# A change to a kernel

A Trainium2 kernel in Tile. Each change is traced through the code before it is run; then its result is given, and at the end why.

## The inputs

From the reference program:

~~~python
D_MODEL = 1024
BATCH = 1
SEQ = 512
DEPTH = 1
GRID_W = 64
NA_HEADS = 16
NA_HEAD_DIM = 64
ATTN_W = NA_HEADS * NA_HEAD_DIM
WIN_R = 8
WIN_C = 16
SSD_EXPAND = 2
D_INNER = SSD_EXPAND * D_MODEL
SSD_HEAD_DIM = 64
SSD_HEADS = D_INNER // SSD_HEAD_DIM
SSD_GROUPS = 8
HEADS_PER_GROUP = SSD_HEADS // SSD_GROUPS
D_STATE = 128
CONV_K = 5
CHUNK = 128
CONV_CH = D_INNER + 2 * SSD_GROUPS * D_STATE
NORM_GROUP = D_INNER // SSD_GROUPS
D_FF = 4 * D_MODEL
N_BRANCH = 2
N_IN = 3 * ATTN_W + D_INNER + CONV_CH + 2 * SSD_HEADS + N_BRANCH * D_MODEL
DN_ALPHA = (2 * DEPTH) ** 0.25
DN_BETA = (8 * DEPTH) ** -0.25
LN_EPS = 1e-5
RMS_EPS = 1e-5
kernel_name = "hybrid_natten_ssd_deepnorm_encoder"
~~~

The reference program's inputs, by name, type and shape:

~~~text
x: float32 [1, 512, 1024]
ln0_g: float32 [1024]
ln0_b: float32 [1024]
w_in: float32 [1, 1024, 11328]
conv_w: float32 [1, 5, 4096]
conv_b: float32 [1, 4096]
a_log: float32 [1, 2, 32]
dt_bias: float32 [1, 2, 32]
d_skip: float32 [1, 32]
ssd_norm_w: float32 [1, 2048]
rpb: float32 [1, 16, 15, 31]
w_attn_br: float32 [1, 1024, 1024]
w_ssd_br: float32 [1, 2048, 1024]
b_gate: float32 [1, 2048]
w_o: float32 [1, 1024, 1024]
ln1_g: float32 [1, 1024]
ln1_b: float32 [1, 1024]
w_ff1: float32 [1, 1024, 4096]
w_ff2: float32 [1, 4096, 1024]
ln2_g: float32 [1, 1024]
ln2_b: float32 [1, 1024]
~~~

## The kernel

This version passes the check below. Parts that the changes do not touch are left out, as marked.

~~~python
import heapq
import random
from contextlib import ExitStack
import numpy as np
import concourse.bass as bass
import concourse.tile as tile
from concourse import mybir
from concourse._compat import with_exitstack
F32 = mybir.dt.float32
F32R = mybir.dt.float32r
I32 = mybir.dt.int32
AF = mybir.ActivationFunctionType
ALU = mybir.AluOpType
PSUM = bass.MemoryType.PSUM
DRAM = bass.MemoryType.DRAM
P = 128
S = 512
D = 1024
NT = S // P
KD = D // P
D_INNER = 2048
D_FF = 4096
NH = 16
HD = 64
GW = 64
G = 8
HPG = 4
SH = 32
CT = 32
OFF_Q, OFF_K, OFF_V, OFF_Z = 0, 1024, 2048, 3072
OFF_X, OFF_B, OFF_C, OFF_DT, OFF_G = 5120, 7168, 8192, 9216, 9280
ALPHA = 2.0 ** 0.25
EPS = 1e-5
RPB_W = 48
BANKS = {"mm": 2, "tr": 2, "cb": 1, "yd": 1, "so": 2}
PC_CW = 0
PC_CB = PC_CW + CT * 5
PC_BG = PC_CB + CT
PC_NW = PC_BG + 16
# ... lines 40 to 43 left out
PC_N = PC_B1 + KD
CC_ID = 0
CC_TF = 128
CC_TB = 256
CC_MI = 384
CC_M0 = 640
CC_N = 896
NUDGES = ((265225, 0.01), (410045, 0.001), (566648, 0.0005), (745606, 0.0005), (658272, 0.001), (17203, 0.0005),
          (943025, 0.0005), (429358, 0.001), (235890, 0.0005), (366213, 0.001))
XN_ENG = (("DVE", "DVE"),) * 4
LN0_BANKS = (("tr", "tr", "yd", "so"), ("tr", "tr", "yd", "tr"))
WDT = ("DVE", 0.66)
W0_ENG = lambda nc: (nc.gpsimd, nc.vector, nc.gpsimd, nc.vector)
HMB_ENG = (("ACT", "DVE") * 4, ("DVE",) * KD)
class Plan:
    LAT = {"PE": 0.18, "DVE": 0.06, "ACT": 0.06, "POOL": 0.06, "SP": 0.0}
    TABLE = 1.28
    def __init__(self, tags):
        self.tags, self.ops, self.tiles = tags, [], {}
    class Tile:
        def __init__(self, plan, name, tag, make):
            self.name, self.tag, self.make, self.ap, self.users = name, tag, make, None, []
            plan.tiles[name] = self
        def __call__(self):
            if self.ap is None:
                self.ap = self.make()
            return self.ap
    def tile(self, name, tag, pool, shape, dtype):
        return Plan.Tile(self, name, tag, lambda: pool.tile(shape, dtype, tag=tag, bufs=self.tags[tag],
                                                            name=name))
    def have(self, name, tag, ap):
        t = Plan.Tile(self, name, tag, None)
        t.ap = ap
        return t
    def op(self, engine, us, fn, r=(), w=(), lock=False, table=None, filler=False, at=0.0):
        self.ops.append(dict(i=len(self.ops), e=engine, us=us, fn=fn, r=list(r), w=list(w), lock=lock,
                             table=table, filler=filler, at=at))
    def order(self, nudges=()):
# ... lines 82 to 101 left out
            o["tiles"] = sorted({k[0] for k in o["r"] + o["w"] if k[0] in self.tiles})
            for t in o["tiles"]:
# ... lines 104 to 139 left out
        left = {t: len(u) for t, u in users.items()}
        held = set()
# ... lines 142 to 150 left out
        ready_at = [o["at"] for o in ops]
        waiting = [i for i in range(n) if not deg[i]]
        ready = {e: [] for e in engines}
        for i in waiting:
# ... lines 155 to 170 left out
                for x in ops[i]["tiles"]:
# ... lines 172 to 185 left out
                    for x in o["tiles"]:
# ... lines 187 to 198 left out
                for x in o["tiles"]:
# ... lines 200 to 227 left out
        at = {i: p for p, i in enumerate(order)}
        pred = [set(p) for p in self.pred]
        slots = {g: [None] * c for g, c in self.tags.items()}
        for i in order:
            for x in ops[i]["tiles"]:
# ... lines 233 to 247 left out
        for _ in range(n):
# ... lines 249 to 275 left out
    def issue(self):
        for i in self.order(NUDGES):
            self.ops[i]["fn"]()
@with_exitstack
def encoder_layer(ctx, tc, x, w_in, w_attn_br, w_ssd_br, w_o, w_ff1, w_ff2, pcols, rows64,
                  d_skip, ln_rows, rpb_pad, consts, lmask, out, dbg=None):
    nc = tc.nc
    def dump(name, ap):
        if dbg is not None and name in dbg:
            nc.sync.dma_start(dbg[name], ap)
    cp = ctx.enter_context(tc.tile_pool(name="cp", bufs=1))
    wp = ctx.enter_context(tc.tile_pool(name="wp", bufs=2))
    dp = ctx.enter_context(tc.tile_pool(name="dp", bufs=1, space=DRAM))
    psx = ctx.enter_context(tc.tile_pool(name="psx", bufs=1, space=PSUM))
    def split_weights(parts, nk, ncol, name, hi, lo, eng=nc.vector, pool=None, after=None):
        st = (pool or wp).tile([P, nk, ncol], F32, tag="ws", name=f"ws_{name}")
        c = 0
        for src, r0, c0, n in parts:
            nc.sync.dma_start(
                st[:, :, c : c + n],
                src[r0 : r0 + nk * P, c0 : c0 + n].rearrange("(k p) c -> p k c", p=P),
            )
            c += n
        hk = nk // 2
        for i, k in enumerate((slice(0, hk), slice(hk, nk))):
            with tc.issue_after(after[i]) if after else ExitStack():
                nc.scalar.activation(hi[:, k], st[:, k], AF.Copy)
            (eng[i] if isinstance(eng, tuple) else eng).tensor_tensor(out=lo[:, k], in0=st[:, k], in1=hi[:, k].bitcast(F32),
                              op=ALU.subtract)
        return hi, lo
    def weights(parts, nk, ncol, name, eng=nc.vector, pool=None, after=None):
        hi = (pool or wp).tile([P, nk, ncol], F32R, tag="wh", name=f"wh_{name}")
        lo = (pool or wp).tile([P, nk, ncol], F32R, tag="wl", name=f"wl_{name}")
        return split_weights(parts, nk, ncol, name, hi, lo, eng, pool, after)
    def mm3(o, lh, ll, rh, rl, start, stop):
        nc.tensor.matmul(o, lh, rh, start=start, stop=False)
        nc.tensor.matmul(o, ll, rh, start=False, stop=False)
        nc.tensor.matmul(o, lh, rl, start=False, stop=stop)
    def rsqrt(pool, v, n, name, keep=None, eng=nc.vector):
        vh = pool.tile([P, n], F32, tag="rs_v", bufs=2, name=f"rs_v_{name}")
        eng.tensor_scalar(out=vh, in0=v, scalar1=EPS, scalar2=None, op0=ALU.add)
        vn = pool.tile([P, n], F32, tag="rs_n", bufs=2, name=f"rs_n_{name}")
        eng.tensor_scalar(out=vn, in0=vh, scalar1=-0.5, scalar2=None, op0=ALU.mult)
        y = pool.tile([P, n], F32, tag="rs_y", bufs=2, name=f"rs_y_{name}") if keep is None else keep
        eng.tensor_scalar(out=y.bitcast(I32), in0=vh.bitcast(I32), scalar1=-0.5,
                                scalar2=float(0x5F3759DF), op0=ALU.mult, op1=ALU.add)
        t = pool.tile([P, n], F32, tag="rs_t", bufs=2, name=f"rs_t_{name}")
        for _ in range(3):
# ... lines 324 to 336 left out
    def layer_norm_core(pool, src, dst, name, keep=None):
        st = pool.tile([P, 2, 6], F32, tag="ln_st", bufs=2, name=f"ln_st_{name}")
        for j in range(2):
            nc.vector.bn_stats(st[:, j, :], src[:, j * 512 : (j + 1) * 512])
        mv, y = keep or (pool.tile([P, 2], F32, tag="ln_mv", bufs=2, name=f"ln_mv_{name}"), None)
        nc.vector.bn_aggr(mv, st)
        r = rsqrt(pool, mv[:, 1:2], 1, name, y)
        nc.vector.tensor_scalar(out=dst, in0=src, scalar1=mv[:, 0:1], scalar2=r, op0=ALU.subtract,
                                op1=ALU.mult)
    hpool = tc.tile_pool(name="hT", bufs=1, reuse_waits="tile")
    xpool = hpool.__enter__()
    hTh = xpool.tile([P, KD, S], F32R, name="hTh")
    hTl = xpool.tile([P, KD, S], F32R, name="hTl")
    ysacc = xpool.tile([P, KD, S], F32, name="ysacc")
    gc = tc.tile_pool(name="gc", bufs=1, reuse_waits="tile")
    gcp = gc.__enter__()
    sb = tc.tile_pool(name="sb", bufs=1, reuse_waits="tile")
    sbp = sb.__enter__()
    ge = tc.tile_pool(name="ge", bufs=1, side="right", reuse_waits="tile")
    gep = ge.__enter__()
    cst = cp.tile([P, CC_N], F32, name="cst")
    pc = cp.tile([P, PC_N], F32, name="pc")
# ... lines 359 to 361 left out
    ones = gcp.tile([P, P], F32, name="ones")
    nc.vector.memset(ones, 1.0)
    eps = cp.tile([P, 1], F32, name="eps")
    nc.vector.memset(eps, EPS)
    warm = cp.tile([P, 1], F32, name="warm")
    nc.scalar.activation(warm, eps, AF.Sqrt)
    def to_channels(xn, t0, nt, gcol, bcol, dsth, dstl, pool, name):
        for k in range(KD):
            tp = psx.tile([P, nt, P], F32, tag="tr", bufs=BANKS["tr"], name=f"tp_{name}_{k}")
            for t in range(nt):
                nc.tensor.transpose(tp[:, t, :], xn[t][:, k * P : (k + 1) * P], ident)
            v = pool.tile([P, nt * P], F32, tag="tc_v", bufs=2, name=f"tc_{name}_{k}")
            nc.scalar.activation(v, tp, AF.Identity, bias=pc[:, bcol + k : bcol + k + 1],
                                 scale=pc[:, gcol + k : gcol + k + 1])
            sl = slice(t0 * P, (t0 + nt) * P)
            nc.vector.tensor_copy(dsth[:, k, sl], v)
            nc.vector.tensor_tensor(out=dstl[:, k, sl], in0=v, in1=dsth[:, k, sl].bitcast(F32),
                                    op=ALU.subtract)
    def project(ps, w, col, width=P):
        wh, wl = w
        for k in range(KD):
            mm3(ps, wh[:, k, col : col + width], wl[:, k, col : col + width], hTh[:, k, :],
                hTl[:, k, :], k == 0, k == KD - 1)
    def by_dir(t, c, g):
        return t[:, c, :].rearrange("p (d h) -> p d h", d=2)[:, :, g * HPG : (g + 1) * HPG]
# ... lines 387 to 391 left out
    def bank(name, tag, shape):
        return plan.tile(name, tag, psx, shape, F32)
    def local(name, tag, shape, dtype=F32):
        return plan.tile(name, tag, sbp, shape, dtype)
    def slab(name, parts, nk, ncol, engs):
        ws = plan.tile(f"ws_{name}", "ws", wp, [P, nk, ncol], F32)
        wh = plan.tile(f"wh_{name}", "wh", wp, [P, nk, ncol], F32R)
        wl = plan.tile(f"wl_{name}", "wl", wp, [P, nk, ncol], F32R)
        c = 0
        keys = []
        for j, (src, r0, c0, n) in enumerate(parts):
# ... lines 403 to 409 left out
        for i, (k, eng) in enumerate(zip((slice(0, hk), slice(hk, nk)), engs)):
# ... lines 411 to 416 left out
        return wh, wl
    def load(key, us, dst, source, at=0.0):
        op("SP", us, lambda: nc.sync.dma_start(dst() if callable(dst) else dst, source),
           r=() if key[0] in (xts[0].name, xts[1].name) else [("behind", 0)], w=[key], at=at)
    xts = [plan.tile(f"xt{t}", "bc", sbp, [P, D], F32) for t in range(NT)]
    xns = [plan.tile(f"xn{t}", "gt", gep, [P, D], F32) for t in range(NT)]
    def load_x(t):
        load((xts[t].name, 0), 1.5, xts[t], x[t * P : (t + 1) * P, :],
             4.6 if t > 1 else 0.0)
# ... lines 426 to 433 left out
    sts = [gcp.tile([P, 2, 6], F32, name=f"ln0_st{t}") for t in range(NT)]
    mv = cp.tile([P, NT, 2], F32, name="ln0_mv")
    rs = cp.tile([P, NT, 2], F32, name="ln0_rs")
    lv = gcp.tile([P, NT, 2], F32, name="ln0_v")
# ... lines 438 to 454 left out
        def newton(pr=pr, vh=vh, nv=nv, y=y):
            v_.reciprocal(y, vh)
            v_.tensor_tensor(out=vh, in0=y, in1=y, op=ALU.mult)
            v_.tensor_tensor(out=vh, in0=vh, in1=nv, op=ALU.mult)
            v_.scalar_tensor_tensor(out=y, in0=vh, scalar=1.5, in1=y, op0=ALU.add, op1=ALU.mult)
            v_.scalar_tensor_tensor(out=rs[:, pr, 1], in0=mv[:, pr, 0], scalar=-1.0, in1=y,
                                    op0=ALU.mult, op1=ALU.mult)
# ... lines 462 to 473 left out
    ws_dt = plan.tile("ws_dt", "cv", sbp, [P, KD, 64], F32)
    wh_dt = plan.tile("wh_dt", "cv", sbp, [P, KD, 64], F32R)
    wl_dt = plan.tile("wl_dt", "cv", sbp, [P, KD, 64], F32R)
# ... lines 477 to 484 left out
    nb0 = gcp.tile([P, KD], F32, name="nb0")
    op("DVE", 0.1, lambda: v_.tensor_scalar(out=nb0, in0=pc[:, PC_B0 : PC_B0 + KD], scalar1=-1.0,
                                            scalar2=None, op0=ALU.mult), r=[("pc", 0)], w=[("nb0", 0)])
    for half in range(2):
# ... lines 489 to 492 left out
                def f_tp(t=t, i=i, tpx=tpx, xn=xns[2 * half + t]):
                    for k in (2 * i, 2 * i + 1):
                        nc.tensor.transpose(tpx()[:, k % 2, t, :], xn()[:, k * P : (k + 1) * P], ident)
                op("PE", 0.25, f_tp, r=[(xns[2 * half + t].name, i // 2), ("ident", 0)],
                   w=[(tpx.name, t)])
        for k in range(KD):
# ... lines 499 to 504 left out
            hb_ = plan.tile(f"hmb{half}_{k}", "t1", sbp, [P, 2, 256], F32)
# ... lines 506 to 527 left out
    r64 = gcp.tile([P, 2, 64], F32, name="r64")
    load(("r64", 0), 0.2, r64, rows64.partition_broadcast(P), 5.0)
    msk = gcp.tile([P, HPG, P], I32, name="msk")
    load(("msk", 0), 0.8, msk, lmask, 5.0)
    dsk = gcp.tile([P, SH], F32, name="dsk")
    load(("dsk", 0), 0.1, dsk, d_skip.partition_broadcast(P), 5.0)
    dt = gcp.tile([P, NT, 64], F32, name="dt")
    amd = gcp.tile([P, NT, 64], F32, name="amd")
    eacs = gcp.tile([P, NT, 64], F32, name="eacs")
    dec = gcp.tile([P, NT, 64], F32, name="dec")
    wst = gcp.tile([P, NT, 64], F32, name="wst")
    ea = gcp.tile([P, 64], F32, name="ea")
    acs_d = dp.tile([G, NT, 2, HPG, P], F32, name="acs_d")
    dtT = plan.tile("dtT", "t2", sbp, [P, 2, 256], F32)
    acsT = plan.tile("acsT", "t2", sbp, [P, 2, 256], F32)
    tpd = bank("tp_dt", "tr", [P, NT, 64])
    scr = plan.tile("dts", "hst", sbp, [P, NT, 2, 256], F32)
    f2 = "p c h -> p (c h)"
    def s64(i):
        return scr().rearrange("p a b f -> p (a b) f")[:, i, :].rearrange("p (c h) -> p c h", c=NT)
    def flat(i):
        return scr().rearrange("p a b f -> p (a b) f")[:, i, :]
    XB, AB, RR, SS, PP, AD = range(6)
    def vop(us, f, r, w, lock=True):
        op("DVE", us, f, r=[(scr.name, q) if isinstance(q, int) else q for q in r],
           w=[(scr.name, q) if isinstance(q, int) else q for q in w], lock=lock)
    def aop(us, f, r, w, table=None):
        op("ACT", us, f, r=[(scr.name, q) if isinstance(q, int) else q for q in r],
           w=[(scr.name, q) if isinstance(q, int) else q for q in w], table=table)
    aop(0.6, lambda: a_.activation(dtT()[:64].rearrange("p a b -> p (a b)"), dtps()[:64], AF.Copy),
        [(dtps.name, 0), (dtps.name, 1)], [(dtT.name, 0)])
    def f_tpd():
        for c in range(NT):
            nc.tensor.transpose(tpd()[:, c, :], dtT()[:64, c // 2, (c % 2) * P : (c % 2 + 1) * P],
                                ident[:64, :64])
# ... lines 563 to 604 left out
    def f_pcs():
        nc.tensor.matmul(pcs()[:, 0, :, 0:32], tri_f, s64(AD)[:, :, 0:32], start=True, stop=True)
        nc.tensor.matmul(pcs()[:, 0, :, 32:64], tri_b, s64(AD)[:, :, 32:64], start=True, stop=True)
        nc.tensor.matmul(pcs()[:, 1], ones, s64(AD), start=True, stop=True)
# ... lines 609 to 611 left out
        def f_acsT(d=d, tri=tri, pt=pt):
            for c in range(NT):
                nc.tensor.matmul(pt()[:32, c * P : (c + 1) * P], s64(AD)[:, c, 32 * d : 32 * d + 32],
                                 tri, start=True, stop=True)
# ... lines 616 to 630 left out
    def project_ops(ps, w, col, half=None):
        wh, wl = w
        sl = slice(0, S) if half is None else slice(half * 256, (half + 1) * 256)
        hk = (0, 1) if half is None else (half,)
        for k in range(KD):
            op("PE", 0.69 if half is None else 0.37, lambda k=k: mm3(
                ps()[:, sl], wh()[:, k, col : col + P], wl()[:, k, col : col + P], hTh[:, k, sl],
                hTl[:, k, sl], k == 0, k == KD - 1),
               r=[(wh.name, k // 4), (wl.name, k // 4)] + [(n, k, q) for n in ("hTh", "hTl") for q in hk],
               w=[(ps.name, half or 0)], filler=True)
    def conv(g, i, ps, ct):
        acc = local(f"cv{g}_{i}", "cv", [P, S])
        def tap(j):
            return pc[:, PC_CW + ct * 5 + j : PC_CW + ct * 5 + j + 1]
# ... lines 645 to 672 left out
    def group_slabs(g):
        wb = slab(f"bc{g}", [(w_in, 0, OFF_B + g * P, P), (w_in, 0, OFF_C + g * P, P)], KD, 256,
                  (nc.gpsimd, nc.gpsimd) if g else W0_ENG(nc)[:2])
        wx = slab(f"x{g}", [(w_in, 0, OFF_X + g * 256, 256)], KD, 256,
                  (nc.gpsimd, nc.gpsimd) if g else W0_ENG(nc)[2:])
        return wb, wx
    def z_project(g):
        wh, wl = slab(f"z{g}", [(w_in, 0, OFF_Z + g * 256, 256)], KD, 256, (nc.gpsimd, nc.gpsimd))
# ... lines 681 to 686 left out
                    def mms(k=k, j=j, c=c, ps=ps):
                        for q in (k, k + 1):
                            mm3(ps()[:, j, :], hTh[:, q, c], hTl[:, q, c], wh()[:, q, :], wl()[:, q, :],
                                q == 0, q == KD - 1)
# ... lines 691 to 697 left out
    def of_pairs(t, g, a, step):
        v = t.rearrange("p c (d h) -> p (c d) h", d=2)[:, :, g * HPG : (g + 1) * HPG]
        return v[:, two(a, step)].unsqueeze(3).to_broadcast([P, 2, HPG, HD])
    def two(a, step):
        e = a + 2 * step
        return slice(a, e if e >= 0 else None, step)
    def heads(t):
        return t.rearrange("p d (h q) -> p d h q", h=HPG)
    def ssd(g, bT, cT, x0, x1):
# ... lines 707 to 710 left out
        def f_tpb():
            for c in range(NT):
                nc.tensor.transpose(tpb()[:, c, :], bT()[:, c * P : (c + 1) * P], ident)
# ... lines 714 to 716 left out
        cb = bank(f"cb{g}", "cb", [P, NT, P])
        def f_cb():
            for c in range(NT):
                sl = slice(c * P, (c + 1) * P)
                nc.tensor.matmul(cb()[:, c, :], bT()[:, sl], cT()[:, sl], start=True, stop=True)
# ... lines 722 to 725 left out
            def f_tpx(c2=c2, tpx=tpx):
                for j in range(2):
                    for i in range(2):
                        c = 2 * c2 + j
                        nc.tensor.transpose(tpx()[:, j, i * P : (i + 1) * P],
                                            xT[i]()[:, c * P : (c + 1) * P], ident)
# ... lines 732 to 743 left out
        def f_coef():
            nc.vector.tensor_tensor(out=coef(), in0=dt[:, :, 32 + g * HPG : 32 + (g + 1) * HPG],
                                    in1=cbd().unsqueeze(2).to_broadcast([P, NT, HPG]), op=ALU.mult)
            nc.vector.tensor_tensor(out=coef(), in0=coef(),
                                    in1=dsk[:, hs].unsqueeze(1).to_broadcast([P, NT, HPG]), op=ALU.add)
        op("DVE", 0.36, f_coef, r=[("dt", 0), ("dsk", 0)] + [(cbd.name, c) for c in range(NT)], w=[(coef.name, 0)], lock=True)
        hst = local(f"hst{g}", "hst", [P, NT, 2, 256])
        def hst8():
            return hst().rearrange("p c d f -> p (c d) f")
        def weighted(c, ds):
            xw = local(f"xw{g}_{c}", "xw", [P, 2, 256])
            def f(c=c, ds=ds):
                x4 = xtok()[:, c, :].rearrange("p (h q) -> p h q", h=HPG)
                if len(ds) == 2:
                    nc.gpsimd.tensor_tensor(
                        out=heads(xw()), in0=x4.unsqueeze(1).to_broadcast([P, 2, HPG, HD]),
                        in1=of_pairs(wst, g, 2 * c, 1), op=ALU.mult)
                else:
                    d = ds[0]
                    nc.gpsimd.tensor_tensor(
                        out=xw()[:, d, :].rearrange("p (h q) -> p h q", h=HPG), in0=x4,
                        in1=by_dir(wst, c, g)[:, d, :].unsqueeze(2).to_broadcast([P, HPG, HD]),
                        op=ALU.mult)
# ... lines 767 to 778 left out
        for step, (src, dst, si, di) in enumerate((((2, 3), (4, -1), (2, 5), (4, 3)),
                                                   ((4, -1), (6, -5), (4, 3), (6, 1)))):
# ... lines 781 to 794 left out
        for c2 in range(2):
            cs = slice(2 * c2, 2 * c2 + 2)
            yd = bank(f"yd{g}_{c2}", "yd", [P, 2, 256])
            for c in (2 * c2, 2 * c2 + 1):
# ... lines 799 to 811 left out
                op("DVE", 0.69, lambda c=c, bc=bc: nc.vector.tensor_tensor(
                    out=bc()[:, 1], in0=bc()[:, 1], in1=cb()[:, c : c + 1, :].to_broadcast([P, HPG, P]),
                    op=ALU.mult), r=[(bc.name, 1), (cb.name, 0)], w=[(bc.name, 1)])
                def f_yd(c=c, bc=bc, yd=yd):
                    for h in range(HPG):
                        nc.tensor.matmul(yd()[:, c % 2, h * HD : (h + 1) * HD], bc()[:, 1, h, :],
                                         xtok()[:, c, h * HD : (h + 1) * HD], start=True, stop=True)
# ... lines 819 to 833 left out
                def f_t1(c=c, d0=d0, d1=d1, ds=ds, yo=yo, t1=t1):
                    if len(ds) == 2:
                        ea4 = of_pairs(eacs, g, 2 * c, 1)
                    else:
                        ea4 = by_dir(eacs, c, g)[:, d0:d1, :].unsqueeze(3).to_broadcast(
                            [P, 1, HPG, HD])
                    nc.vector.tensor_tensor(out=heads(t1()[:, d0:d1]), in0=heads(yo()[:, d0:d1]),
                                            in1=ea4, op=ALU.mult)
# ... lines 842 to 864 left out
        def small(w, f, *r):
            op("POOL", 0.29, f, r=[(rt[n].name, 0) for n in r], w=[(rt[w].name, 0)], lock=True)
# ... lines 867 to 878 left out
        for _ in range(3):
# ... lines 880 to 895 left out
            def f_tpy(i=i, tpy=tpy):
                for c in range(NT):
                    nc.tensor.transpose(tpy()[:, c, :], yz()[:, c, i * P : (i + 1) * P], ident)
# ... lines 899 to 908 left out
        wh, wl = slab(f"sbr{g}", [(w_ssd_br, g * 256, 0, D)], 2, D, SBR_ENG)
# ... lines 910 to 924 left out
    def merge_gates(d2, br):
        wg = weights([(w_in, 0, OFF_G + br * D + d2 * 256, 256)], KD, 256, f"g{d2}_{br}")
        gt = gep.tile([P, 2, S], F32, tag="gt", bufs=4, name=f"gt{d2}_{br}")
        for j in range(2):
            d = 2 * d2 + j
            ps = psx.tile([P, S], F32, tag="mm", bufs=BANKS["mm"], name=f"ps_g{d}_{br}")
            project(ps, wg, j * P)
            nc.scalar.activation(gt[:, j, :], ps, AF.Sigmoid,
                                 bias=pc[:, PC_BG + br * KD + d : PC_BG + br * KD + d + 1])
        return gt
    def gate_ops(d2, br):
        wg = slab(f"g{d2}_{br}", [(w_in, 0, OFF_G + br * D + d2 * 256, 256)], KD, 256,
                  (nc.vector, nc.vector))
        gt = plan.tile(f"gt{d2}_{br}", "gt", gep, [P, 2, S], F32)
# ... lines 939 to 947 left out
    SBR_ENG = (nc.gpsimd, nc.gpsimd)
# ... lines 949 to 968 left out
    apool = tc.tile_pool(name="ap", bufs=1, reuse_waits="tile")
    app = apool.__enter__()
    aT = app.tile([P, KD, S], F32, tag="aT", name="aT")
    vpool = tc.tile_pool(name="vp", bufs=1, reuse_waits="tile")
    vpp = vpool.__enter__()
    vhl = vpp.tile([P, 4, NH // 2, 4, HD], F32R, name="vhl")
    hb = tc.tile_pool(name="hb", bufs=1, reuse_waits="tile")
    hbp = hb.__enter__()
    hBh = hbp.tile([P, KD, S], F32R, name="hBh")
    hBl = hbp.tile([P, KD, S], F32R, name="hBl")
    blk = "p (r b j) -> p b r j"
    for k in range(KD):
        for src, dst in ((hTh, hBh), (hTl, hBl)):
            nc.vector.tensor_copy(dst[:, k, :].rearrange("p (b r j) -> p b r j", r=8, b=4),
                                  src[:, k, :].bitcast(F32).rearrange(blk, r=8, b=4))
    for s in range(2):
        pss = [psx.tile([P, 512], F32, tag=tag, bufs=BANKS[tag], name=f"ps_v{s}_{b}")
               for b, tag in enumerate(("so", "tr", "so", "tr"))]
        for k0 in (0, 4):
# ... lines 988 to 1001 left out
    at = tc.tile_pool(name="at", bufs=1, reuse_waits="tile")
    atp = at.__enter__()
    klz = atp.tile([P, 2, S], F32R, name="klz")
    nc.gpsimd.memset(klz.bitcast(F32), 0.0)
    def q_views(src, dst):
        s3 = src.rearrange("p (r c) -> p r c", r=8)[:, ::-1, :]
        s4 = s3[:, :, 8:56].rearrange("p r (m i) -> p m r i", m=3)
        return ([(s4[:, m, :, ::-1], dst[:, m + 1]) for m in range(3)]
                + [(s3[:, :, 56:64][:, :, ::-1], dst[:, 0, :, 8:16]),
                   (s3[:, :, 0:8][:, :, ::-1], dst[:, 0, :, 0:8])])
    for pr in range(NH // 2):
        wqk = weights([(w_in, 0, OFF_Q + pr * P, P), (w_in, 0, OFF_K + pr * P, P)], KD, 256, f"qk{pr}")
        psq = psx.tile([P, S], F32, tag="mm", bufs=BANKS["mm"], name=f"ps_q{pr}")
        project(psq, wqk, 0)
        qf = atp.tile([P, S], F32, tag="qf", name=f"qf{pr}")
        nc.scalar.activation(qf, psq, AF.Copy, scale=0.125)
        qs = atp.tile([P, 2, 4, 8, 16], F32R, tag="qs", name=f"qs{pr}")
        halves = (slice(0, HD), slice(HD, P))
# ... lines 1020 to 1025 left out
        psk = psx.tile([P, S], F32, tag="mm", bufs=BANKS["mm"], name=f"ps_k{pr}")
        project(psk, wqk, P)
        kf = atp.tile([P, S], F32, tag="kf", name=f"kf{pr}")
        nc.scalar.activation(kf, psk, AF.Copy)
        kh = atp.tile([P, 2, S], F32R, tag="kh", name=f"kh{pr}")
# ... lines 1031 to 1035 left out
        for hh in range(2):
# ... lines 1037 to 1039 left out
            raw = atp.tile([P, 8, 32], F32, tag="raw", bufs=2, name=f"raw{h}")
# ... lines 1041 to 1045 left out
            bias = atp.tile([P, 2, 2, 8, 16], F32, tag="bias", name=f"bias{h}")
            for half in range(2):
                nc.gpsimd.tensor_tensor(
                    out=bias[:, 0, half], in0=raw[:, :, half * 16 : half * 16 + 16],
                    in1=cst[:, CC_MI + half * P : CC_MI + (half + 1) * P].rearrange(
                        "p (r j) -> p r j", r=8), op=ALU.add)
                nc.gpsimd.tensor_tensor(
                    out=bias[:, 1, half], in0=raw[:, :, (1 - half) * 16 : (1 - half) * 16 + 16],
                    in1=cst[:, CC_M0 + half * P : CC_M0 + (half + 1) * P].rearrange(
                        "p (r j) -> p r j", r=8), op=ALU.add)
            sc = atp.tile([P, 4, 256], F32, tag="sc", bufs=2, name=f"sc{h}")
            mx = atp.tile([P, 4], F32, tag="mx", bufs=2, name=f"mx{h}")
            sums = atp.tile([P, 4], F32, tag="sums", bufs=2, name=f"sums{h}")
            for m2 in range(2):
                pss = psx.tile([P, 2, 256], F32, tag="so", bufs=BANKS["so"], name=f"pss{h}_{m2}")
                for j in range(2):
                    m = 2 * m2 + j
                    bsl = slice(m - 1, m + 1) if m else slice(0, 4, 3)
                    nc.tensor.matmul(pss[:, j, :], qs[:, hh, m], kh_g[:, bsl], start=True, stop=False)
                    nc.tensor.matmul(pss[:, j, :], qs[:, hh, m], kl_g[:, bsl], start=False,
                                     stop=True)
                for j in range(2):
                    m = 2 * m2 + j
                    nc.vector.tensor_tensor_reduce(
                        out=sc[:, m, :], in0=pss[:, j, :],
                        in1=bias[:, 1 if m == 0 else 0].rearrange("p a r j -> p (a r j)"), scale=1.0,
                        scalar=-3.0e38, op0=ALU.add, op1=ALU.max, accum_out=mx[:, m : m + 1])
            nc.vector.tensor_scalar(out=mx, in0=mx, scalar1=-1.0, scalar2=None, op0=ALU.mult)
# ... lines 1074 to 1081 left out
            for b2 in range(2):
                tp = psx.tile([P, 2, 2, P], F32, tag="tr", bufs=BANKS["tr"], name=f"tp_p{h}_{b2}")
# ... lines 1084 to 1090 left out
                pth = atp.tile([P, 2, 2, P], F32R, tag="pth", bufs=3, name=f"pth{h}_{b2}")
                ptl = atp.tile([P, 2, 2, P], F32R, tag="ptl", bufs=3, name=f"ptl{h}_{b2}")
                nc.scalar.activation(pth, tp, AF.Copy)
                nc.vector.tensor_tensor(out=ptl, in0=tp, in1=pth.bitcast(F32), op=ALU.subtract)
                pts.append((pth, ptl))
            po = psx.tile([P, 4, P], F32, tag="yd", bufs=BANKS["yd"], name=f"po{h}")
            def pv(b, w0, nw, m0, start, stop):
                th, tl = (t[:, b % 2, w0 : w0 + nw, :] for t in pts[b // 2])
                v = vhl[:, b, pr, 2 * hh : 2 * hh + 2, :]
                nc.tensor.matmul(po[:, m0 : m0 + nw, :], v, th, start=start, stop=False)
                nc.tensor.matmul(po[:, m0 : m0 + nw, :], v, tl, start=False, stop=stop)
# ... lines 1102 to 1106 left out
            low = atp.tile([P, 4, P], F32, tag="low", name=f"low{h}")
            nc.scalar.activation(low[hp], po[HD - hh * HD : P - hh * HD], AF.Copy)
            pov, lov = (t[hp].rearrange("p m (r i) -> p m r i", r=8) for t in (po, low))
            for (dv, sv), (_, lv) in zip(q_views(aT[hp, pr, :], pov), q_views(aT[hp, pr, :], lov)):
# ... lines 1111 to 1115 left out
    agp = tc.tile_pool(name="ag", bufs=1, reuse_waits="tile")
    ag = agp.__enter__()
    aTh = ag.tile([P, KD, S], F32R, name="aTh")
    aTl = ag.tile([P, KD, S], F32R, name="aTl")
    for k in range(KD):
        ins = nc.scalar.activation(aTh[:, k], aT[:, k], AF.Copy)
        nc.vector.tensor_tensor(out=aTl[:, k], in0=aT[:, k], in1=aTh[:, k].bitcast(F32),
                                op=ALU.subtract)
    ya = app.tile([P, KD, S], F32, tag="aT", name="ya")
    for d2 in range(4):
        wa = weights([(w_attn_br, 0, d2 * 256, 256)], KD, 256, f"abr{d2}",
                     nc.vector if d2 else nc.gpsimd,
                     after=(ins.ins, ins.ins) if d2 == 1 else None)
        for j in range(2):
            d = 2 * d2 + j
            ps = psx.tile([P, S], F32, tag="mm", bufs=BANKS["mm"], name=f"ps_abr{d}")
            for k in range(KD):
                mm3(ps, wa[0][:, k, j * P : (j + 1) * P], wa[1][:, k, j * P : (j + 1) * P],
                    aTh[:, k, :], aTl[:, k, :], k == 0, k == KD - 1)
            nc.scalar.activation(ya[:, d, :], ps, AF.Copy)
    agp.__exit__(None, None, None)
    rx0 = tc.tile_pool(name="rx0", bufs=1, side="right", reuse_waits="tile")
    rx0p = rx0.__enter__()
    rows0 = rx0p.tile([P, 2, D], F32, name="rows0")
    def first_norm(t, xt, eng):
        nc.sync.dma_start(xt, x[t * P : (t + 1) * P, :])
        mean, rstd = ln0[t]
        eng.tensor_scalar(out=xt, in0=xt, scalar1=mean, scalar2=rstd, op0=ALU.subtract,
                                op1=ALU.mult)
        eng.tensor_tensor(out=xt, in0=xt, in1=rows0[:, 0, :], op=ALU.mult)
        eng.tensor_tensor(out=xt, in0=xt, in1=rows0[:, 1, :], op=ALU.add)
        return xt
    gp = tc.tile_pool(name="gp", bufs=1, side="right", reuse_waits="tile")
    gpp = gp.__enter__()
    mgh = gpp.tile([P, KD, S], F32R, name="mgh")
    mgl = gpp.tile([P, KD, S], F32R, name="mgl")
    for d2 in range(4):
# ... lines 1153 to 1155 left out
        for j in range(2):
            d = 2 * d2 + j
            g0, g1 = ga[:, j, :], gs[:, j, :]
            nc.gpsimd.tensor_tensor(out=g1, in0=g1, in1=ysacc[:, d, :], op=ALU.mult)
            nc.vector.tensor_tensor(out=g0, in0=ya[:, d, :], in1=g0, op=ALU.mult)
            nc.vector.tensor_tensor(out=g0, in0=g0, in1=g1, op=ALU.add)
            nc.scalar.activation(mgh[:, d, :], g0, AF.Copy)
            nc.vector.tensor_tensor(out=mgl[:, d, :], in0=g0, in1=mgh[:, d, :].bitcast(F32),
                                    op=ALU.subtract)
        if d2 == 0:
            for i in range(2):
                nc.sync.dma_start(rows0[:, i, :], ln_rows[i].partition_broadcast(P))
        if d2 == 2:
            h0 = {t: first_norm(t, rx0p.tile([P, D], F32, name=f"xr{t}"), nc.vector)
                  for t in range(2)}
    def row(i):
        r = gep.tile([P, D], F32, tag="gt", bufs=4, name=f"row{i}")
        nc.sync.dma_start(r, ln_rows[i].partition_broadcast(P))
        return r
    row1 = [row(2), row(3)]
# ... lines 1176 to 1178 left out
    fp = ctx.enter_context(tc.tile_pool(name="fp", bufs=1, reuse_waits="tile"))
    h1Th = fp.tile([P, KD, S], F32R, tag="h1Th", name="h1Th")
    h1Tl = fp.tile([P, KD, S], F32R, tag="h1Tl", name="h1Tl")
    acc = [fp.tile([P, D], F32, name=f"acc{t}") for t in range(NT)]
    h0.update({t: first_norm(t, acc[t], nc.gpsimd) for t in (2, 3)})
    w3p = ctx.enter_context(tc.tile_pool(name="w3", bufs=1, reuse_waits="tile"))
    ep = tc.tile_pool(name="ep", bufs=1, reuse_waits="tile")
    epp = ep.__enter__()
    wo_pool = tc.tile_pool(name="wo", bufs=1, reuse_waits="tile")
    wop = wo_pool.__enter__()
    def ff1_half(w1, j, ps, half):
        c = slice(half * 256, (half + 1) * 256)
        for k in range(KD):
            mm3(ps[:, c], w1[0][:, k, j * P : (j + 1) * P], w1[1][:, k, j * P : (j + 1) * P],
                h1Th[:, k, c], h1Tl[:, k, c], k == 0, k == KD - 1)
    def third(pool, name, shape=[P, KD, 256]):
        return [pool.tile(shape, F32R, tag=n, name=f"{n}_{name}") for n in ("wh3", "wl3")]
    wos = []
    for s in range(4):
        part = [(w_o, 0, s * 256, 256)]
        wos.append(weights(part, KD, 256, f"o{s}") if s < 2 else split_weights(
            part, KD, 256, f"o{s}", *third(wop if s == 2 else w3p, f"o{s}")))
    for t2 in range(2):
        toks = (2 * t2, 2 * t2 + 1)
        for s in range(4):
            cs = slice(s * 256, (s + 1) * 256)
            wo = wos[s]
            tag = ("mm", "so")[s % 2]
            pss = {t: psx.tile([P, 256], F32, tag=tag, bufs=BANKS[tag], name=f"ps_o{t}_{s}")
                   for t in toks}
            for k in range(KD):
                for t in toks:
                    ts_ = slice(t * P, (t + 1) * P)
                    mm3(pss[t], mgh[:, k, ts_], mgl[:, k, ts_], wo[0][:, k, :], wo[1][:, k, :],
                        k == 0, k == KD - 1)
# ... lines 1214 to 1216 left out
        if t2:
            early = []
            for s in range(2):
                w1 = weights([(w_ff1, 0, s * 256, 256)], KD, 256, f"f1_0_{s}")
                for j in range(2):
                    tag = ("so", "yd", "cb", "so")[2 * s + j]
                    ps = psx.tile([P, S], F32, tag=tag, bufs=BANKS[tag], name=f"ps_f1_0_{2 * s + j}")
                    ff1_half(w1, j, ps, 0)
# ... lines 1225 to 1232 left out
    ffp = ctx.enter_context(tc.tile_pool(name="ffp", bufs=1, reuse_waits="tile"))
    NQ = D_FF // D
    blocks = ffp.tile([P, 2, 2, 4, 256], F32R, tag="gl", bufs=1, name="blocks")
    pairs = [(blocks[:, i, 0], blocks[:, i, 1]) for i in range(2)]
    turn = [0]
    def ff2(ps, t, wh, wl, k0):
        ts_ = slice(t * P, (t + 1) * P)
        for k in range(4):
            mm3(ps, gh[:, k0 + k, ts_], gl[:, k0 + k, ts_], wh[:, k, :], wl[:, k, :],
                k0 + k == 0, k0 + k == KD - 1)
    def ff2_strassen(fq, r2):
        w = [ffp.tile([P, KD, 512], F32, tag="wr", bufs=2, name=f"w2r_{fq}_{n}") for n in range(2)]
        for n in range(2):
            for i in range(2):
                r0 = fq * D + i * 512
                nc.sync.dma_start(
                    w[n][:, 4 * i : 4 * i + 4, :],
                    w_ff2[r0 : r0 + 512, n * 512 : (n + 1) * 512].rearrange("(k p) c -> p k c", p=P))
        b = {(i, n): w[n][:, 4 * i : 4 * i + 4, :] for i in range(2) for n in range(2)}
        a = {(m, i): r2[:, 4 * i : 4 * i + 4, m * 256 : (m + 1) * 256] for m in range(2)
             for i in range(2)}
        halves = (slice(0, 2), slice(2, 4))
        def total(dst, x, y, op, eng):
            for d, k in zip(dst, halves):
                eng.tensor_tensor(out=d, in0=x[:, k], in1=y[:, k], op=op)
            return dst
        def split(hi, lo, src):
            for x, k in zip(src, halves):
                nc.scalar.activation(hi[:, k], x, AF.Copy)
                nc.vector.tensor_tensor(out=lo[:, k], in0=x, in1=hi[:, k].bitcast(F32),
                                        op=ALU.subtract)
            return hi, lo
        def cut(x):
            return [x[:, k] for k in halves]
        def left(name, x, y=None, op=ALU.add):
            hi, lo = pairs[turn[0] % len(pairs)]
            turn[0] += 1
            if y is None:
                return split(hi, lo, cut(x))
            t = ffp.tile([P, 4, 256], F32, tag="asum", bufs=1, name=f"as_{fq}_{name}")
            return split(hi, lo, total(cut(t), x, y, op, nc.vector))
        def right(name, x, y=None, op=ALU.add, dst=None):
            if y is None:
                x = cut(x)
            elif dst is not None:
                x = total(cut(dst), x, y, op, nc.gpsimd)
            else:
                x = total([gep.tile([P, 2, 512], F32, tag="gt", bufs=4, name=f"wt_{fq}_{name}_{i}")
                           for i in range(2)], x, y, op, nc.gpsimd)
            return split(wp.tile([P, 4, 512], F32R, tag="wh", name=f"wh_f2_{fq}_{name}"),
                         wp.tile([P, 4, 512], F32R, tag="wl", name=f"wl_f2_{fq}_{name}"), x)
        def banks(name, *tags):
            return [psx.tile([P, 512], F32, tag=t, bufs=BANKS[t], name=f"ps_f2_{fq}_{name}_{j}")
                    for j, t in enumerate(tags)]
        def product(pss, l, r):
            for k in range(4):
                for j, ps in enumerate(pss):
                    ts_ = slice(j * P, (j + 1) * P)
                    mm3(ps, l[0][:, k, ts_], l[1][:, k, ts_], r[0][:, k, :], r[1][:, k, :],
                        k == 0, k == 3)
        begun = set()
        def into(pss, m, n, op=ALU.add):
            cs = slice(n * 512, (n + 1) * 512)
            for j, ps in enumerate(pss):
                o = acc[2 * m + j][:, cs]
                if fq == 0 and (m, n) not in begun:
                    assert op is ALU.add
                    nc.vector.scalar_tensor_tensor(out=o, in0=o, scalar=ALPHA, in1=ps, op0=ALU.mult,
                                                   op1=ALU.add)
                else:
                    nc.vector.tensor_tensor(out=o, in0=o, in1=ps, op=op)
            begun.add((m, n))
        sub = ALU.subtract
        p3 = banks("3", "so", "so")
        product(p3, left("3", a[0, 0]), right("3", b[0, 1], b[1, 1], sub))
        into(p3, 0, 1)
        into(p3, 1, 1)
        p6 = banks("6", "yd", "cb")
        product(p6, left("6", a[1, 0], a[0, 0], sub), right("6", b[0, 1], b[0, 0], dst=b[0, 1]))
        into(p6, 1, 1)
        p4 = banks("4", "tr", "tr")
        product(p4, left("4", a[1, 1]), right("4", b[1, 0], b[0, 0], sub))
        into(p4, 0, 0)
        into(p4, 1, 0)
        p2 = banks("2", "so", "so")
        product(p2, left("2", a[1, 0], a[1, 1]), right("2", b[0, 0]))
        into(p2, 1, 0)
        into(p2, 1, 1, sub)
        r5 = right("5", b[1, 1])
        p1 = banks("1", "yd", "cb")
        product(p1, left("1", a[0, 0], a[1, 1]), right("1", b[0, 0], b[1, 1], dst=b[0, 0]))
        into(p1, 0, 0)
        into(p1, 1, 1)
        p5 = banks("5", "tr", "tr")
        product(p5, left("5", a[0, 0], a[0, 1]), r5)
        into(p5, 0, 1)
        into(p5, 0, 0, sub)
        p7 = banks("7", "so", "so")
        product(p7, left("7", a[0, 1], a[1, 1], sub), right("7", b[1, 0], b[1, 1], dst=b[1, 0]))
        into(p7, 0, 0)
    for fq in range(NQ):
        last = fq == NQ - 1
        if last:
            gh = ffp.tile([P, KD, S], F32R, tag="gh", bufs=1, name="gh3")
            gl = ffp.tile([P, KD, S], F32R, tag="gl", bufs=1, name="gl3")
        else:
            r2 = ffp.tile([P, KD, S], F32, tag="gh", bufs=1, name=f"r2_{fq}")
        for s in range(4):
            part = [(w_ff1, 0, fq * D + s * 256, 256)]
            if fq == 0 and s == 2:
                w1 = split_weights(part, KD, 256, "f1_0_2", *third(w3p, "f1_0_2"))
            elif fq or s > 1:
                w1 = weights(part, KD, 256, f"f1_{fq}_{s}")
            for j in range(2):
                f = 2 * s + j
                if fq == 0 and s < 2:
                    w1, ps = early[f]
                    ff1_half(w1, j, ps, 1)
                else:
                    ps = psx.tile([P, S], F32, tag="mm", bufs=BANKS["mm"], name=f"ps_f1_{fq}_{f}")
# ... lines 1353 to 1355 left out
                rl = ffp.tile([P, S], F32, tag="rl", bufs=2, name=f"rl{fq}_{f}")
                nc.scalar.activation(rl, ps, AF.Relu)
                if not last:
                    ins = nc.scalar.activation(r2[:, f, :], rl, AF.Square)
                else:
                    nc.vector.tensor_tensor(out=rl, in0=rl, in1=ps, op=ALU.mult)
                    nc.scalar.activation(gh[:, f, :], rl, AF.Copy)
                    nc.vector.tensor_tensor(out=gl[:, f, :], in0=rl, in1=gh[:, f, :].bitcast(F32),
                                            op=ALU.subtract)
                if fq == 0 and f == 4:
                    for t in range(NT):
                        for i, o in ((0, ALU.mult), (1, ALU.add)):
                            aff = nc.gpsimd.tensor_tensor(out=acc[t], in0=acc[t], in1=row1[i], op=o)
                            if t == 0 and i == 0:
                                tc.add_manual_dep(aff.ins, ins.ins.name, mybir.DependencyInfo(
                                    mybir.DependencyClass.Sync, mybir.DependencyReason.DATA),
                                    reason="behind the first channels")
        if not last:
            if fq == 0:
                third_pair = third(w3p, "blocks", [P, 2, 4, 256])
                pairs += [tuple(x[:, i] for x in third_pair) for i in range(2)]
            ff2_strassen(fq, r2)
    r0 = (NQ - 1) * D
    w2h = ffp.tile([P, KD, 512], F32R, tag="wr", bufs=2, name="w2h")
    w2l = ffp.tile([P, KD, 512], F32R, tag="wr", bufs=2, name="w2l")
    for k0 in (0, 4):
        split_weights([(w_ff2, r0 + k0 * P, 0, 512)], 4, 512, f"f2_3_0_{k0}",
                      w2h[:, k0 : k0 + 4], w2l[:, k0 : k0 + 4])
    slabs = [[(w2h[:, k0 : k0 + 4], w2l[:, k0 : k0 + 4]) for k0 in (0, 4)],
             [weights([(w_ff2, r0 + k0 * P, 512, 512)], 4, 512, f"f2_3_1_{k0}") for k0 in (0, 4)]]
    row2 = [row(4), row(5)]
    for t in range(NT):
        st = ffp.tile([P, 2, 6], F32, tag="ln2_st", bufs=2, name=f"ln2_st{t}")
        for i, slab in enumerate(slabs):
            ps = psx.tile([P, 512], F32, tag="mm", bufs=BANKS["mm"], name=f"ps_f2_3_{t}_{i}")
            for k0, w2 in zip((0, 4), slab):
                ff2(ps, t, *w2, k0)
            cs = slice(i * 512, (i + 1) * 512)
            nc.vector.tensor_tensor(out=acc[t][:, cs], in0=ps, in1=acc[t][:, cs], op=ALU.add)
            nc.vector.bn_stats(st[:, i, :], acc[t][:, cs])
        mv = ffp.tile([P, 2], F32, tag="ln2_mv", bufs=2, name=f"ln2_mv{t}")
        nc.vector.bn_aggr(mv, st)
        r = rsqrt(ffp, mv[:, 1:2], 1, f"2_{t}")
        for c in range(2):
            cs = slice(c * 512, (c + 1) * 512)
            nc.vector.scalar_tensor_tensor(out=acc[t][:, cs], in0=acc[t][:, cs], scalar=mv[:, 0:1],
                                           in1=row2[0][:, cs], op0=ALU.subtract, op1=ALU.mult)
            nc.vector.scalar_tensor_tensor(out=acc[t][:, cs], in0=acc[t][:, cs], scalar=r,
                                           in1=row2[1][:, cs], op0=ALU.mult, op1=ALU.add)
            nc.sync.dma_start(out[t * P : (t + 1) * P, cs], acc[t][:, cs])
    ge.__exit__(None, None, None)
def constants():
# ... lines 1408 to 1422 left out
def lay_out(inp):
    def cols(v, n):
        return v.reshape(n, P).T
# ... lines 1426 to 1432 left out
    arrays = {
        "x": a["x"][0], "w_in": a["w_in"][0], "w_attn_br": a["w_attn_br"][0],
        "w_ssd_br": a["w_ssd_br"][0], "w_o": a["w_o"][0], "w_ff1": a["w_ff1"][0],
        "w_ff2": a["w_ff2"][0], "pcols": pcols,
        "rows64": np.concatenate([a["dt_bias"].reshape(1, 64), a["a_log"].reshape(1, 64)]),
        "d_skip": a["d_skip"][0],
# ... lines 1439 to 1444 left out
def kernel(**inputs):
    import concourse.bacc as bacc
    from concourse.bass_utils import run_bass_kernel_spmd
    nc = bacc.Bacc("TRN2", target_bir_lowering=False, num_devices=1)
    arrays = {f"in_{k}": v for k, v in lay_out(inputs).items()}
    args = [nc.dram_tensor(k, v.shape, mybir.dt.from_np(v.dtype), kind="ExternalInput").ap()
            for k, v in arrays.items()]
    args.append(nc.dram_tensor("out_0", (S, D), F32, kind="ExternalOutput").ap())
    with tile.TileContext(nc, schedule_with_timeline_sim=True) as tc:
        encoder_layer(tc, *args)
    r = run_bass_kernel_spmd(nc, [arrays], core_ids=[0])
    return r.results[0]["out_0"].reshape(1, S, D)
~~~

## The check

Each version is built for the chip and then run in the instruction-level simulator with its race detector on. The run must end, and the outputs must be finite and agree with the reference within bounds. A version can fail by a data race, a semaphore race, a deadlock, NaN or inf, wrong values, a read of memory that it has not written, or a refusal by the build. The simulator fills memory that was never written with NaN and refuses most reads of bytes that still belong to an earlier tile. Tile gives a tile its slot at its first write; tiles of one tag take their slots in the order in which the code first writes them, while other ready work may be reordered; a deadlock over slots is found when the kernel is built. The race detector takes semaphore waits and drains, with what follows from them, as order. Queue order serves between TensorE's matmuls and transposes, except in the row-tile case below; on another engine it does not order a compute instruction's write after an earlier compute instruction's read, whatever the distance. It also counts as data races, when nothing orders them, two engines on one PSUM bank and 32-partition quadrant, reads included; two matmuls from different row tiles of one tiling mode into one bank and quadrant; and two Pool instructions in which different Q7 cores both read or both write the same 16 partitions, the cores being counted from each operand's start partition. A wait on an engine's compute instruction covers its earlier compute instructions. Most reads of SBUF or PSUM bytes last written under another tensor's name are refused, padding included.

## Change 1, to the kernel above

~~~diff
--- before.py
+++ after.py
@@ -1241,20 +1241,23 @@
             mm3(ps, gh[:, k0 + k, ts_], gl[:, k0 + k, ts_], wh[:, k, :], wl[:, k, :],
                 k0 + k == 0, k0 + k == KD - 1)
     def ff2_strassen(fq, r2):
-        w = [ffp.tile([P, KD, 512], F32, tag="wr", bufs=2, name=f"w2r_{fq}_{n}") for n in range(2)]
-        for n in range(2):
-            for i in range(2):
-                r0 = fq * D + i * 512
-                nc.sync.dma_start(
-                    w[n][:, 4 * i : 4 * i + 4, :],
-                    w_ff2[r0 : r0 + 512, n * 512 : (n + 1) * 512].rearrange("(k p) c -> p k c", p=P))
-        b = {(i, n): w[n][:, 4 * i : 4 * i + 4, :] for i in range(2) for n in range(2)}
+        def rows(i, n, h=slice(0, 4)):
+            r0 = fq * D + i * 512
+            return w_ff2[r0 : r0 + 512, n * 512 : (n + 1) * 512].rearrange(
+                "(k p) c -> p k c", p=P)[:, h]
+        def block(i, n):
+            t = ffp.tile([P, 4, 512], F32, tag="wr", bufs=4, name=f"w2r_{fq}_{i}{n}")
+            nc.sync.dma_start(t, rows(i, n))
+            return t
+        def plus(t, i, n):
+            nc.gpsimd.dma_start(t, rows(i, n), accum_op=ALU.add)
+            return t
         a = {(m, i): r2[:, 4 * i : 4 * i + 4, m * 256 : (m + 1) * 256] for m in range(2)
              for i in range(2)}
         halves = (slice(0, 2), slice(2, 4))
-        def total(dst, x, y, op, eng):
+        def total(dst, x, y, op):
             for d, k in zip(dst, halves):
-                eng.tensor_tensor(out=d, in0=x[:, k], in1=y[:, k], op=op)
+                nc.vector.tensor_tensor(out=d, in0=x[:, k], in1=y[:, k], op=op)
             return dst
         def split(hi, lo, src):
             for x, k in zip(src, halves):
@@ -1270,17 +1273,11 @@
             if y is None:
                 return split(hi, lo, cut(x))
             t = ffp.tile([P, 4, 256], F32, tag="asum", bufs=1, name=f"as_{fq}_{name}")
-            return split(hi, lo, total(cut(t), x, y, op, nc.vector))
-        def right(name, x, y=None, op=ALU.add, dst=None):
-            if y is None:
-                x = cut(x)
-            elif dst is not None:
-                x = total(cut(dst), x, y, op, nc.gpsimd)
-            else:
-                x = total([gep.tile([P, 2, 512], F32, tag="gt", bufs=4, name=f"wt_{fq}_{name}_{i}")
-                           for i in range(2)], x, y, op, nc.gpsimd)
+            return split(hi, lo, total(cut(t), x, y, op))
+        def right(name, x):
             return split(wp.tile([P, 4, 512], F32R, tag="wh", name=f"wh_f2_{fq}_{name}"),
-                         wp.tile([P, 4, 512], F32R, tag="wl", name=f"wl_f2_{fq}_{name}"), x)
+                         wp.tile([P, 4, 512], F32R, tag="wl", name=f"wl_f2_{fq}_{name}"),
+                         x if isinstance(x, list) else cut(x))
         def banks(name, *tags):
             return [psx.tile([P, 512], F32, tag=t, bufs=BANKS[t], name=f"ps_f2_{fq}_{name}_{j}")
                     for j, t in enumerate(tags)]
@@ -1303,32 +1300,40 @@
                     nc.vector.tensor_tensor(out=o, in0=o, in1=ps, op=op)
             begun.add((m, n))
         sub = ALU.subtract
+        b01, b10, b11, b00 = block(0, 1), block(1, 0), block(1, 1), block(0, 0)
+        plus(b01, 1, 1)
+        plus(b10, 0, 0)
+        neg = [gep.tile([P, 2, 512], F32, tag="gt", bufs=4, name=f"neg_{fq}_{i}") for i in range(2)]
+        for i, k in enumerate(halves):
+            nc.scalar.activation(neg[i], b11[:, k], AF.Copy, scale=-1.0)
+            nc.gpsimd.dma_start(neg[i], rows(0, 0, k), accum_op=ALU.add)
         p3 = banks("3", "so", "so")
-        product(p3, left("3", a[0, 0]), right("3", b[0, 1], b[1, 1], sub))
+        product(p3, left("3", a[0, 0]), right("3", b01))
         into(p3, 0, 1)
         into(p3, 1, 1)
-        p6 = banks("6", "yd", "cb")
-        product(p6, left("6", a[1, 0], a[0, 0], sub), right("6", b[0, 1], b[0, 0], dst=b[0, 1]))
-        into(p6, 1, 1)
-        p4 = banks("4", "tr", "tr")
-        product(p4, left("4", a[1, 1]), right("4", b[1, 0], b[0, 0], sub))
+        p4 = banks("4", "yd", "cb")
+        product(p4, left("4", a[1, 1]), right("4", b10))
         into(p4, 0, 0)
         into(p4, 1, 0)
-        p2 = banks("2", "so", "so")
-        product(p2, left("2", a[1, 0], a[1, 1]), right("2", b[0, 0]))
+        p2 = banks("2", "tr", "tr")
+        product(p2, left("2", a[1, 0], a[1, 1], sub), right("2", b00))
+        plus(b00, 0, 1)
         into(p2, 1, 0)
         into(p2, 1, 1, sub)
-        r5 = right("5", b[1, 1])
+        p5 = banks("5", "so", "so")
+        product(p5, left("5", a[0, 0], a[0, 1], sub), right("5", b11))
+        plus(b11, 1, 0)
+        into(p5, 0, 0)
+        into(p5, 0, 1, sub)
         p1 = banks("1", "yd", "cb")
-        product(p1, left("1", a[0, 0], a[1, 1]), right("1", b[0, 0], b[1, 1], dst=b[0, 0]))
+        product(p1, left("1", a[0, 0], a[1, 1], sub), right("1", neg))
         into(p1, 0, 0)
         into(p1, 1, 1)
-        p5 = banks("5", "tr", "tr")
-        product(p5, left("5", a[0, 0], a[0, 1]), r5)
-        into(p5, 0, 1)
-        into(p5, 0, 0, sub)
+        p6 = banks("6", "tr", "tr")
+        product(p6, left("6", a[1, 0], a[0, 0], sub), right("6", b00))
+        into(p6, 1, 1)
         p7 = banks("7", "so", "so")
-        product(p7, left("7", a[0, 1], a[1, 1], sub), right("7", b[1, 0], b[1, 1], dst=b[1, 0]))
+        product(p7, left("7", a[0, 1], a[1, 1], sub), right("7", b11))
         into(p7, 0, 0)
     for fq in range(NQ):
         last = fq == NQ - 1
@@ -1372,16 +1377,13 @@
                                     reason="behind the first channels")
         if not last:
             if fq == 0:
-                third_pair = third(w3p, "blocks", [P, 2, 4, 256])
-                pairs += [tuple(x[:, i] for x in third_pair) for i in range(2)]
+                pairs += [tuple(x[:, i] for x in third(w3p, "blocks", [P, 2, 4, 256]))
+                          for i in range(2)]
             ff2_strassen(fq, r2)
     r0 = (NQ - 1) * D
-    w2h = ffp.tile([P, KD, 512], F32R, tag="wr", bufs=2, name="w2h")
-    w2l = ffp.tile([P, KD, 512], F32R, tag="wr", bufs=2, name="w2l")
-    for k0 in (0, 4):
-        split_weights([(w_ff2, r0 + k0 * P, 0, 512)], 4, 512, f"f2_3_0_{k0}",
-                      w2h[:, k0 : k0 + 4], w2l[:, k0 : k0 + 4])
-    slabs = [[(w2h[:, k0 : k0 + 4], w2l[:, k0 : k0 + 4]) for k0 in (0, 4)],
+    slabs = [[split_weights([(w_ff2, r0 + k0 * P, 0, 512)], 4, 512, f"f2_3_0_{k0}", *[
+                  ffp.tile([P, 4, 512], F32R, tag="wr", bufs=4, name=f"w2{n}_{k0}") for n in "hl"])
+              for k0 in (0, 4)],
              [weights([(w_ff2, r0 + k0 * P, 512, 512)], 4, 512, f"f2_3_1_{k0}") for k0 in (0, 4)]]
     row2 = [row(4), row(5)]
     for t in range(NT):
~~~

### Trace

**1. Hunks in order.**
- `w` (two [P,8,512] tiles, tag "wr", bufs=2) and the dict `b` give way to `rows`, `block` ([P,4,512], "wr", bufs=4, SP load) and `plus` (accumulating DMA on the Pool queue). `total` loses `eng`.
- `left` drops the engine argument. `right` loses its sums and takes one tile or a list of two halves.
- Product section: four loads, three early accumulations, `neg` tiles (tag "gt"), order p3, p4, p2, p5, p1, p6, p7, new signs, PSUM tags reassigned.
- `third_pair` is inlined: `third(w3p, "blocks", ...)` now stands inside the list comprehension. Tags "wh3", "wl3".
- `w2h`/`w2l` become four [P,4,512] F32R tiles on "wr".

**2. Space and shapes.** Old "wr": 2 × 8 × 512 × 4 = 32768 bytes per partition. New: 4 × 4 × 512 × 4 = 32768. `neg[i]` is 2 × 512 × 4 = 4096 bytes, the size the removed `wt` tiles had under "gt". `rows(0, 0, k)` gives [128,2,512] against `neg[i]` [128,2,512]. In `right`, `x if isinstance(x, list) else cut(x)` passes two [P,2,512] pieces either way, and `split` zips them with `halves`. No size or shape mismatch appears.

**3. Is the new algebra right?** Operands as the code forms them: M3 = A00(B01+B11); M4 = A11(B10+B00); M2 = (A10−A11)B00; M5 = (A00−A01)B11; M1 = (A00−A11)(B00−B11); M6 = (A10−A00)(B00+B01); M7 = (A01−A11)(B11+B10).
- C01 = M3−M5 = A00B01 + A01B11.
- C10 = M4+M2 = A11B10 + A10B00.
- C00 = M4+M5+M1+M7: the A11B00, A00B11, A01B11, A11B11 and A11B10 terms cancel, leaving A00B00 + A01B10.
- C11 = M3−M2+M1+M6: leaves A10B01 + A11B11.

The `into` calls carry exactly these signs. For `fq == 0` the first touches are p3 on (0,1) and (1,1), p4 on (0,0) and (1,0), all with the default add, so `assert op is ALU.add` holds and ALPHA is applied once per block.

**4. Are the accumulating DMAs legal and ordered?** `nc.gpsimd.dma_start(..., accum_op=ALU.add)` is issued from Pool. The Trainium skill's DMA page ties per-element accumulation to SWDGE, which this is; source and destination are both F32, so no cast. That page also warns that another access to the bytes may be lost unless the earlier DMA's semaphore is waited on. `plus(b01, 1, 1)` follows the SP load of the same tile, a write after a write that Tile tracks and waits on. `plus(b00, 0, 1)` stands after `right("2", b00)`, whose ACT and DVE reads make it a write after reads. `plus(b11, 1, 0)` stands after the two `neg` activations and `right("5", b11)`. The `neg` accumulation follows the ACT write of `neg[i]`. All sources are DRAM input `w_ff2`, never written. These close through tracked dependencies on the named tiles.

**5. Values at each read.** p6 reads b00 after `plus(b00, 0, 1)`: B00+B01. p7 reads b11 after `plus(b11, 1, 0)`: B11+B10. `neg` is −B11 from the activation with `scale=-1.0`, then +B00 from DRAM. Each product receives what step 3 assumed.

**6. PSUM tags.** so, so / yd, cb / tr, tr / so, so / yd, cb / tr, tr / so, so. Every reuse follows `into` calls on the previous holder, which precede it in the code. p5's "so" follows p3's `into`; p7's follows p5's. No cycle arises from the banks alone.

**7. "gt" ring.** `row1` holds two of the four slots until the Pool affine ops at `f == 4` of quarter 0; two `neg` tiles per quarter take the rest, and each is finished at p1. `row2` comes after all of them. This drains.

**8. How often does `third` run?** The new line is `pairs += [tuple(x[:, i] for x in third(w3p, "blocks", [P, 2, 4, 256])) for i in range(2)]`. The inner generator belongs to the element expression, so its iterable is evaluated once per `i`. `third` runs twice, each time calling `pool.tile(shape, F32R, tag=n, ...)` for "wh3" and "wl3". Before, one call gave both halves. Now i=0 gives pair A, of which half 0 is kept, and i=1 gives pair B, of which half 1 is kept: two tiles per tag.

**9. How many slots do those tags have?** `w3p` is opened with `bufs=1`, and `third` passes no `bufs`. A and B therefore share one slot in "wh3", and likewise in "wl3". Keeping disjoint halves does not help, because the slot belongs to a whole tile.

**10. Run the turns.** `pairs` has 4 entries before the first `ff2_strassen`. Quarter 0 has turns 0 to 6: p3 blocks0, p4 blocks1, p2 A, p5 B, p1 blocks0, p6 blocks1, p7 A. Quarter 1 has turns 7 to 13, quarter 2 turns 14 to 20. Turn mod 4 puts A at 2, 6, 10, 14, 18 and B at 3, 7, 11, 15, 19.

A takes the slot at p2's `split`. B's first write is p5's `nc.scalar.activation(hi[:, k], x, AF.Copy)` in quarter 0. It needs A released, and the release depends on all of A's accessors, up to turn 18 in quarter 2.

**11. Could A's later uses run before B's first write?** A at turn 6 is p7, whose banks are "so". Tiles of one tag are first written in code order, and p5's two "so" tiles come first; p5's matmuls read B. So p7 waits for p5, p5 for B, B for A's release, and the release for p7. A second loop: `asum` has bufs=1, and turn 3's sum is held until `split` writes it into B, so the sums for turn 4 onward, including p7's, cannot take the slot. Reordering of ready work breaks neither loop.

**12. The second call's repeated name.** Both calls yield names "wh3_blocks" and "wl3_blocks". Whether the builder objects to a repeated name does not follow from the printed lines; the slot cycle needs no such rule.

**13. Last quarter.** Four "wr" tiles, written h0, l0, h4, l4 through `split_weights`, are read by `ff2` as `wh[:, k, :]` with k 0 to 3. The previous occupants end with quarter 2. Sound by itself.

**14. Weighing.** Algebra, DMA accumulation, banks and the "wr" and "gt" rings hold. Some lines of the FF1 loop are left out but do not bear on `third`. The two-call `third` leaves a cycle on every schedule: B waits for A's release, A's remaining uses wait behind B. The forecast is a deadlock over slots, expected when the kernel is built.

Verdict before the run: it deadlocks (chance of passing: 4 in 100).

### Result

The version deadlocked.

~~~text
DeadlockException: Deadlock detected!
Tile ws_f1_1_2_9102 (needed by I-9103, InstDMACopy from kernel.py::294) is waiting for a slot of tag 'ws' of pool 'wp' (bufs=2); all of that tag's slots are held by ws_f1_1_0_8974, ws_f1_1_1_9038.
Tile w2r_1_11_9232 (needed by I-9233, InstDMACopy from kernel.py::1250) is waiting for a slot of tag 'wr' of pool 'ffp' (bufs=4); all of that tag's slots are held by w2r_0_00_8668, w2r_0_11_8666, w2r_1_01_9228, w2r_1_10_9230.
Tile wh3_blocks_8660 (needed by I-8807, InstActivation from kernel.py::1264) is waiting for a slot of tag 'wh3' of pool 'w3' (bufs=1); all of that tag's slots are held by wh3_blocks_8658.
Tile wh_f2_0_6_8898 (needed by I-8900, InstActivation from kernel.py::1264) is waiting for a slot of tag 'wh' of pool 'wp' (bufs=2); all of that tag's slots are held by wh_f2_0_1_8855, wh_f2_0_5_8811.
Tile as_0_1_8848 (needed by I-8849, InstTensorTensor from kernel.py::1260) is waiting for a slot of tag 'asum' of pool 'ffp' (bufs=1); all of that tag's slots are held by as_0_5_8804.
If the tiles on a line above must be live at the same time, raise bufs= for their tag or give some of them another tag.
  line 1455, in kernel: with tile.TileContext(nc, schedule_with_timeline_sim=True) as tc:
~~~

## Trying a fix

Steps 8 to 11 found this fault. The message's wh3_blocks_8660, needed by the activation at line 1264, is step 8's second tile and wh3_blocks_8658 its first, in pool w3 with bufs=1; as_0_1_8848 behind as_0_5_8804 is step 11's second loop. One `third` call must supply both halves.

~~~diff
--- before.py
+++ after.py
@@ -1378,6 +1378,6 @@
         if not last:
             if fq == 0:
-                pairs += [tuple(x[:, i] for x in third(w3p, "blocks", [P, 2, 4, 256]))
-                          for i in range(2)]
+                third_pair = third(w3p, "blocks", [P, 2, 4, 256])
+                pairs += [tuple(x[:, i] for x in third_pair) for i in range(2)]
             ff2_strassen(fq, r2)
     r0 = (NQ - 1) * D
~~~

One call gives one tile per tag, so turns 2 and 3 write disjoint halves of a tile already in its slot, and no release is needed between them. The space stays as it was. The remaining risk is a second fault that the deadlock hid: the accumulating DMAs on the Pool queue, their order against the readers of b00 and b11, or the "gt" ring with `row1`. The trace found these sound, so passing is the likelier outcome. Chance of passing: 85 in 100.

The patched version passed the check.

The patched version passed the check, and was not run on a chip. The run confirms that a single `third` call removes the deadlock and that it hid no second fault the check can see. The patch cures the fault for the check, adds no ordering, and gives up only the inlining of `third_pair`; the new products, accumulating DMAs and rings stay. No single hunk of those was tested alone.

## Why change 1 failed

A tile takes its slot at its first write, as the check states, and the slot stays taken until the tile's last use, so with one slot the second tile's first write waits for every use of the first. The build deadlocks when one of those uses itself waits, directly or through another tag's slots, for the second tile's write, as p7's use of the first tile does here. Taking disjoint halves of each does not change that. Before the change one call, held in `third_pair`, made a single tile per tag, and both entries of `pairs` were halves of it.

On a chip. The build stops while the instructions are being ordered, so no program exists and nothing reaches a chip.

The trace in hindsight. The forecast before the run was right, and steps 8 to 11 decided it. Recounted, turns 0 to 20 cover three quarters, and A falls on 2, 6, 10, 14 and 18, as written. The doubt in step 12 over repeated names is settled for this build: the complaint is about slots, not names. The patched version differs from the failing one only in the lines of `third`, so its pass agrees with steps 3 to 7 and 13 on algebra, DMA accumulation, banks and rings, as far as the check tests them.

To carry over. When a tile allocation is inlined into a comprehension, count how often the call is evaluated, and compare the tiles it makes with `bufs` of their tag and with the turns in which each is used.
